# Start-up of the first projections, operand prefetch buffers, matmul order and the RMS-norm scale computation

A Trainium2 kernel in Tile, reviewed for correctness before it was run.

## The reference

~~~python
import jax, jax.numpy as jnp
from jax import lax
import numpy as np
D_MODEL = 2048
BATCH = 1
SEQ = 256
DEPTH = 2
CHUNK = 64
EXPAND = 2
D_INNER = EXPAND * D_MODEL
HEAD_DIM = 128
N_HEADS = D_INNER // HEAD_DIM
N_LEFT_CHUNKS = 8
BAND = (N_LEFT_CHUNKS + 1) * CHUNK
REL_CLIP = 256
N_REL = 2 * REL_CLIP + 1
Q_BLOCK = 128
N_A_LAYERS = DEPTH // 2
N_B_LAYERS = DEPTH - N_A_LAYERS
EPS = 1e-6
NEG_INF = -1e30
kernel_name = "yoco_chunked_relbias_forgetting_attn"
def rms_norm(x, g):
    xf = x.astype(jnp.float32)
    y = xf * lax.rsqrt(jnp.mean(xf * xf, axis=-1, keepdims=True) + EPS)
    return (y * g.astype(jnp.float32)).astype(x.dtype)
def split_heads(t):
    return t.reshape(t.shape[0], t.shape[1], N_HEADS, HEAD_DIM)
def chunked_relbias_attention(q, k, v, rel_bias):
    b, s = q.shape[0], q.shape[1]
    n_chunks = s // CHUNK
    pad = N_LEFT_CHUNKS * CHUNK
    k_pad = jnp.pad(k, ((0, 0), (pad, 0), (0, 0), (0, 0)))
    v_pad = jnp.pad(v, ((0, 0), (pad, 0), (0, 0), (0, 0)))
    qi = jnp.arange(CHUNK)[:, None]
    kj = jnp.arange(BAND)[None, :]
    rel_idx = jnp.clip(pad + qi - kj, -REL_CLIP, REL_CLIP) + REL_CLIP
    bias = rel_bias.astype(jnp.float32)[:, rel_idx]
    scale = HEAD_DIM ** -0.5
    band_pos = jnp.arange(BAND)
    def one_chunk(c):
        start = c * CHUNK
        q_c = lax.dynamic_slice_in_dim(q, start, CHUNK, axis=1)
        k_c = lax.dynamic_slice_in_dim(k_pad, start, BAND, axis=1)
        v_c = lax.dynamic_slice_in_dim(v_pad, start, BAND, axis=1)
        sc = jnp.einsum('bqhd,bkhd->bhqk', q_c, k_c).astype(jnp.float32) * scale + bias
        valid = (start + band_pos) >= pad
        sc = jnp.where(valid[None, None, None, :], sc, NEG_INF)
        p = jax.nn.softmax(sc, axis=-1).astype(v.dtype)
        return jnp.einsum('bhqk,bkhd->bqhd', p, v_c)
    out = lax.map(one_chunk, jnp.arange(n_chunks))
    return jnp.moveaxis(out, 0, 1).reshape(b, s, N_HEADS, HEAD_DIM)
def forgetting_attention(q, k, v, cum_logf_h):
    s = q.shape[1]
    scale = HEAD_DIM ** -0.5
    outs = []
    for i in range(s // Q_BLOCK):
        q0 = i * Q_BLOCK
        end = q0 + Q_BLOCK
        q_b = q[:, q0:end]
        k_b = k[:, :end]
        v_b = v[:, :end]
        sc = jnp.einsum('bqhd,bkhd->bhqk', q_b, k_b).astype(jnp.float32) * scale
        decay = cum_logf_h[:, :, q0:end, None] - cum_logf_h[:, :, None, :end]
        causal = (q0 + jnp.arange(Q_BLOCK))[:, None] >= jnp.arange(end)[None, :]
        sc = jnp.where(causal[None, None], sc + decay, NEG_INF)
        p = jax.nn.softmax(sc, axis=-1).astype(v.dtype)
        outs.append(jnp.einsum('bhqk,bkhd->bqhd', p, v_b))
    return jnp.concatenate(outs, axis=1)
def setup_inputs(seed: int = 0) -> dict:
    key = jax.random.key(seed)
    ks = jax.random.split(key, 16)
    f32 = jnp.float32
    d_scale = D_MODEL ** -0.5
    out_scale = 0.5 * D_INNER ** -0.5
    x = jax.random.normal(ks[0], (BATCH, SEQ, D_MODEL), f32)
    a_norm = 1.0 + 0.02 * jax.random.normal(ks[1], (N_A_LAYERS, D_MODEL), f32)
    a_w_in = d_scale * jax.random.normal(ks[2], (N_A_LAYERS, D_MODEL, 4 * D_INNER), f32)
    a_rel_bias = 0.1 * jax.random.normal(ks[3], (N_A_LAYERS, N_HEADS, N_REL), f32)
    a_w_out = out_scale * jax.random.normal(ks[4], (N_A_LAYERS, D_INNER, D_MODEL), f32)
    kv_norm = 1.0 + 0.02 * jax.random.normal(ks[5], (D_MODEL,), f32)
    kv_w = d_scale * jax.random.normal(ks[6], (D_MODEL, 2 * D_INNER), f32)
    f_w = d_scale * jax.random.normal(ks[7], (D_MODEL, N_HEADS), f32)
    f_b = jnp.linspace(1.0, 5.0, N_HEADS, dtype=f32) + 0.1 * jax.random.normal(ks[8], (N_HEADS,), f32)
    b_norm = 1.0 + 0.02 * jax.random.normal(ks[9], (N_B_LAYERS, D_MODEL), f32)
    b_w_in = d_scale * jax.random.normal(ks[10], (N_B_LAYERS, D_MODEL, 2 * D_INNER), f32)
    b_w_out = out_scale * jax.random.normal(ks[11], (N_B_LAYERS, D_INNER, D_MODEL), f32)
    final_norm = 1.0 + 0.02 * jax.random.normal(ks[12], (D_MODEL,), f32)
    return {"x": x, "a_norm": a_norm, "a_w_in": a_w_in, "a_rel_bias": a_rel_bias,
            "a_w_out": a_w_out, "kv_norm": kv_norm, "kv_w": kv_w, "f_w": f_w,
            "f_b": f_b, "b_norm": b_norm, "b_w_in": b_w_in, "b_w_out": b_w_out,
            "final_norm": final_norm}
def reference(x, a_norm, a_w_in, a_rel_bias, a_w_out, kv_norm, kv_w, f_w, f_b,
              b_norm, b_w_in, b_w_out, final_norm):
    b, s, _ = x.shape
    k_sh = v_sh = cum_logf_h = None
    for layer in range(DEPTH):
        if layer < N_A_LAYERS:
            h = rms_norm(x, a_norm[layer])
            q, k, v, g = jnp.split(h @ a_w_in[layer], 4, axis=-1)
            o = chunked_relbias_attention(split_heads(q), split_heads(k), split_heads(v),
                                          a_rel_bias[layer]).reshape(b, s, D_INNER)
            x = x + (o * jax.nn.silu(g)) @ a_w_out[layer]
        else:
            if layer == N_A_LAYERS:
                h_kv = rms_norm(x, kv_norm)
                k_s, v_s = jnp.split(h_kv @ kv_w, 2, axis=-1)
                k_sh, v_sh = split_heads(k_s), split_heads(v_s)
                logf = jax.nn.log_sigmoid((h_kv @ f_w + f_b).astype(jnp.float32))
                cum_logf_h = jnp.transpose(jnp.cumsum(logf, axis=1), (0, 2, 1))
            lb = layer - N_A_LAYERS
            h = rms_norm(x, b_norm[lb])
            q, g = jnp.split(h @ b_w_in[lb], 2, axis=-1)
            o = forgetting_attention(split_heads(q), k_sh, v_sh, cum_logf_h).reshape(b, s, D_INNER)
            x = x + (o * jax.nn.silu(g)) @ b_w_out[lb]
    return rms_norm(x, final_norm)
_drawn_inputs = setup_inputs
def setup_inputs(seed=0):
    import zlib
    import numpy as np
    out = dict(_drawn_inputs(seed))
    spreads = {}
    factors = {'a_norm': 8.0,
     'a_rel_bias': 8.0,
     'kv_norm': 8.0,
     'f_w': 2.932,
     'b_norm': 8.0,
     'final_norm': 2.903}
    for name, (base, spread) in spreads.items():
        noise = np.random.default_rng([zlib.crc32(name.encode()), seed]).standard_normal(out[name].shape)
        drawn = base * np.exp(spread * noise) if base else spread * noise
        out[name] = __import__('jax').numpy.asarray(drawn.astype(out[name].dtype))
    for name, factor in factors.items():
        out[name] = (out[name] * factor).astype(out[name].dtype)
    return out
~~~

## The kernel before

This version passed the check below.

~~~python
import numpy as np
from contextlib import ExitStack
import concourse.bass as bass
import concourse.tile as tile
from concourse import mybir
from concourse.masks import make_identity
from concourse._compat import with_exitstack
F32 = mybir.dt.float32
F32R = mybir.dt.float32r
BF16 = mybir.dt.bfloat16
AF = mybir.ActivationFunctionType
OP = mybir.AluOpType
AX = mybir.AxisListType
P = 128
S = 256
NT = S // P
D = 2048
DI = 4096
H = 32
DH = 128
CHUNK = 64
REL = 256
NREL = 2 * REL + 1
EPS = 1e-6
NEG = -1e30
SCALE = DH ** -0.5
KD = D // P
KI = DI // P
HG = 2
NG = H // HG
GC = HG * DH
UN = 512
KB = 2
SQ = 32
NQ = P // SQ
RAW = 3
SPLIT = 4
DEPTH = 3
LATE = 8
KEPT = 5
BIG = 8
TERMS = 8
HEAT = 9
WAIT = 8
QK_STEPS = {0: 1, 6: 1, 7: 2}
PV_STEPS = {0: 1, 6: 1, 7: 2}
B1_STEPS = {0: 1, 6: 1, 7: 2}
B2_STEPS = {0: 1, 6: 1, 7: 2}
def r32(ap):
    return ap.bitcast(F32)
@with_exitstack
def trunk(ctx, tc, x, x_t, gains, a_w_in, a_rel, a_w_out, kv_w, f_w, f_b, b_w_in, b_w_out, final_norm, out):
    nc = tc.nc
    pe, act, dve, pool, sp = nc.tensor, nc.scalar, nc.vector, nc.gpsimd, nc.sync
    const = ctx.enter_context(tc.tile_pool(name="const", bufs=1))
    big = ctx.enter_context(tc.tile_pool(name="big", bufs=16))
    stream = ctx.enter_context(tc.tile_pool(name="stream", bufs=3))
    att = ctx.enter_context(tc.tile_pool(name="att", bufs=1))
    small = ctx.enter_context(tc.tile_pool(name="small", bufs=2))
    ps_acc = ctx.enter_context(tc.tile_pool(name="ps_acc", bufs=4, space=bass.MemoryType.PSUM))
    ps_at = ctx.enter_context(tc.tile_pool(name="ps_at", bufs=4, space=bass.MemoryType.PSUM))
    dram = ctx.enter_context(tc.tile_pool(name="dram", bufs=1, space=bass.MemoryType.DRAM))
    def bank(name):
        return ps_at.tile([P, 512], F32, name=name, tag="at")
    def big_tile(shape, dt, name):
        return big.tile(shape, dt, name=name, tag="big")
    xf = x.rearrange("b (t p) d -> p (b t) d", p=P)
    of = out.rearrange("b (t p) d -> p (b t) d", p=P)
    ident = const.tile([P, P], F32, name="ident")
    make_identity(nc, ident)
    gain = const.tile([P, 3 * KD], F32, name="gain")
    act.dma_start(out=gain, in_=gains)
    def heat(n):
        z = const.tile([P, P + UN], BF16, name="zeros")
        dve.memset(z, 0.0)
        ps = bank("heat")
        for i in range(n):
            pe.matmul(ps, z[:, :P], z[:, P:], start=i == 0, stop=i == n - 1)
    heat(HEAT)
    GA, GKV, GB = 0, KD, 2 * KD
    def rstd_of(ssq, name):
        v = small.tile([P, NT], F32, name=f"v_{name}", tag="rs_v")
        dve.tensor_scalar(v, ssq, 1.0 / D, EPS, op0=OP.mult, op1=OP.add)
        sd = small.tile([P, NT], F32, name=f"sd_{name}", tag="rs_sd")
        act.activation(sd, v, AF.Sqrt)
        y = small.tile([P, NT], F32, name=f"y_{name}", tag="rs_y")
        dve.reciprocal(y, sd)
        r = const.tile([P, NT], F32, name=f"rstd_{name}")
        e = small.tile([P, NT], F32, name=f"e_{name}", tag="rs_e")
        dve.tensor_mul(e, y, y)
        dve.tensor_mul(e, e, v)
        dve.tensor_scalar(e, e, -0.5, 1.5, op0=OP.mult, op1=OP.add)
        dve.tensor_mul(r, y, e)
        hr = const.tile([P, NT], F32, name=f"half_{name}")
        dve.tensor_scalar(hr, r, 0.5, None, op0=OP.mult)
        return r, hr
    class Stat:
        def __init__(self, name, n):
            self.hi = [big_tile([P, BIG, S], F32R, name=f"{name}h{i}") for i in range(n // BIG)]
            self.lo = [big_tile([P, BIG, S], F32R, name=f"{name}l{i}") for i in range(n // BIG)]
        def h(self, k):
            return self.hi[k // BIG][:, k % BIG, :]
        def l(self, k):
            return self.lo[k // BIG][:, k % BIG, :]
    def advance(side, n=1):
        if side is not None:
            for _ in range(n):
                next(side, None)
    def finish(side):
        advance(side, 99)
    def split_x(dst, src_ps, k, g0, like=lambda v: v, by_dve=False):
        hi, lo = like(dst.h(k)), like(dst.l(k))
        gk = gain[:, g0 + k:g0 + k + 1]
        if by_dve:
            dve.tensor_scalar(hi, src_ps, gk, None, op0=OP.mult)
        else:
            act.activation(hi, src_ps, AF.Copy, scale=gk)
        dve.scalar_tensor_tensor(lo, src_ps, gk, r32(hi), op0=OP.mult, op1=OP.subtract)
    def x_to_T(src, k0, outs):
        banks = []
        for c in range(0, 4, 2):
            ps = bank(f"xT_{k0 + c}")
            for i in range(2):
                for t in range(NT):
                    pe.transpose(ps[:, i * S + t * P:i * S + (t + 1) * P],
                                 src[t][:, (c + i) * P:(c + i + 1) * P], ident)
            banks.append(ps)
        for c in range(4):
            for dst, g0 in outs:
                split_x(dst, banks[c // 2][:, c % 2 * S:(c % 2 + 1) * S], k0 + c, g0)
            yield
    done = []
    def mm3(acc, lhs, k, t, hi, lo, nk):
        ts = slice(t * P, (t + 1) * P)
        pe.matmul(acc[t], lhs.h(k)[:, ts], hi, start=k == 0, stop=False)
        pe.matmul(acc[t], lhs.h(k)[:, ts], lo, start=False, stop=False)
        done.append(pe.matmul(acc[t], lhs.l(k)[:, ts], hi, start=False, stop=k == nk - 1))
    class Feed:
        def __init__(self, todo):
            self.todo = iter(todo)
            self.ready, self.loaded = [], []
            self.splits = []
        def load(self, spec, b, first):
            raw = stream.tile([P, KB, UN], F32, name=f"{spec['name']}_raw{b}", tag="raw", bufs=RAW)
            for j in range(KB) if first else [slice(None)]:
                if first:
                    first(j)
                sp.dma_start(out=raw[:, j], in_=spec["w"][b][:, j])
            return raw
        def begin(self, first=None):
            spec, b = next(self.todo, (None, 0))
            if spec:
                self.loaded.append((spec, b, self.load(spec, b, first)))
        def prepare(self, ahead=True, parts=(slice(None),)):
            if not self.loaded:
                self.begin()
            if not self.loaded:
                return
            spec, b, raw = self.loaded.pop(0)
            nm, h = spec["name"], b - (spec["nk"] // KB - spec["late"])
            if 0 <= h < spec["kept"]:
                both = big_tile([P, 2, KB, UN], F32R, f"{nm}_keep{b}")
                hi, lo = both[:, 0], both[:, 1]
            else:
                hi = stream.tile([P, KB, UN], F32R, name=f"{nm}_hi{b}", tag="hi", bufs=SPLIT)
                lo = stream.tile([P, KB, UN], F32R, name=f"{nm}_lo{b}", tag="lo", bufs=SPLIT)
            for j in parts:
                act.activation(hi[:, j], raw[:, j], AF.Copy)
                self.splits.append(dve.tensor_sub(lo[:, j], raw[:, j], r32(hi[:, j])))
            self.ready.append((hi, lo))
            while ahead and len(self.loaded) < RAW:
                n = len(self.loaded)
                self.begin()
                if len(self.loaded) == n:
                    break
        def fill(self):
            while len(self.ready) <= DEPTH:
                n = len(self.ready)
                self.prepare()
                if len(self.ready) == n:
                    break
        def get(self):
            self.fill()
            return self.ready.pop(0)
    def spec(name, w, nk, late=0, kept=0):
        return dict(name=name, w=w, nk=nk, late=late, kept=kept)
    def whole(spec):
        return [(spec, b) for b in range(spec["nk"] // KB)]
    qkvg, todo = [], []
    for g in range(NG):
        qkvg.append(spec(f"aqk{g}", a_w_in[2 * g], KD))
        qkvg.append(spec(f"avg{g}", a_w_in[2 * g + 1], KD))
    ao = [spec(f"ao{u}", a_w_out[u], KI) for u in range(4)]
    for sp_ in qkvg + ao:
        todo += whole(sp_)
    for g in range(NG):
        qkvg.append(spec(f"bqg{g}", b_w_in[g], KD))
        qkvg.append(spec(f"bkv{g}", kv_w[g], KD))
    bo = [spec(f"bo{u}", b_w_out[u], KI, LATE if u == 3 else 0, KEPT if u == 3 else 0) for u in range(4)]
    for sp_ in qkvg[2 * NG:]:
        todo += whole(sp_)
    ao_order = [i for sp_ in ao for i in whole(sp_)]
    bo_order = [i for sp_ in bo for i in whole(sp_)]
    bo_order.insert(KI // KB + WAIT, bo_order.pop(KI // KB - 1))
    todo += bo_order
    feed = Feed(todo)
    order = iter(qkvg)
    class Unit:
        def __init__(self, lhs, sp_):
            self.lhs, self.nk, self.late = lhs, sp_["nk"], sp_["late"]
            self.acc = [ps_acc.tile([P, UN], F32, name=f"{sp_['name']}_acc{t}", tag="acc") for t in range(NT)]
            self.held, self.left = [], self.nk // KB
        def step(self, b):
            hi, lo = feed.get()
            hold = b >= self.nk // KB - self.late
            if hold:
                self.held.append((b, hi, lo))
            for j in range(KB):
                for t in range(1 if hold else NT):
                    mm3(self.acc, self.lhs, b * KB + j, t, hi[:, j], lo[:, j], self.nk)
            self.left -= 1
            if not self.left:
                for b, hi, lo in self.held:
                    for j in range(KB):
                        mm3(self.acc, self.lhs, b * KB + j, 1, hi[:, j], lo[:, j], self.nk)
    def unit(lhs):
        u = Unit(lhs, next(order))
        for b in range(u.nk // KB):
            u.step(b)
            yield u.acc
    def project(lhs, order, begun, closed, sides):
        units = {}
        for sp_, b in order:
            u = int(sp_["name"][-1])
            if u not in units:
                units[u] = Unit(lhs, sp_)
            units[u].step(b)
            begun(u, b)
            for side, steps in sides:
                if steps:
                    steps[0] -= 1
                    while steps and steps[0] <= 0:
                        next(side, None)
                        steps.pop(0)
            if not units[u].left:
                more = closed(u, units[u].acc)
                if more:
                    sides.append(more)
        for side, _ in sides:
            finish(side)
    def turn(src, n, name):
        y = att.tile([P, NQ, n, SQ], F32, name=f"{name}Y", tag="Y")
        dve.transpose(y, src.rearrange("p n (j u) -> p j n u", u=SQ))
        z = att.tile([P, NQ, n, SQ], F32, name=f"{name}Z", tag="Z")
        for i in range(NQ):
            for j in range(NQ):
                pool.dma_start(out=z[j * SQ:(j + 1) * SQ, i], in_=y[i * SQ:(i + 1) * SQ, j])
        return z
    def evac_scaled(acc, c0, c1, rs, dst):
        for t in range(NT):
            act.activation(dst[:, t], acc[t][:, c0:c1], AF.Copy, scale=rs[:, t:t + 1])
    def split(srcs, tag):
        n, nt = len(srcs), srcs[0].shape[1]
        hi = att.tile([P, n, nt * P], F32R, name=f"{tag}h", tag=f"{tag}h")
        lo = att.tile([P, n, nt * P], F32R, name=f"{tag}l", tag=f"{tag}l")
        for k, src in enumerate(srcs):
            h, l = (v[:, k].rearrange("p (t i u) -> p t i u", t=nt, u=SQ) for v in (hi, lo))
            act.activation(h, src, AF.Copy)
            dve.tensor_sub(l, src, r32(h))
        return hi, lo
    def dot3(out_, a, b, start=True, stop=True):
        pe.matmul(out_, a[0], b[0], start=start, stop=False)
        pe.matmul(out_, a[0], b[1], start=False, stop=False)
        pe.matmul(out_, a[1], b[0], start=False, stop=stop)
    def attention(g, biases, qk, vg, half, ocat):
        z = turn(qk.rearrange("p t (c d) -> p (t c) d", d=DH), NT * 2 * HG, "qk")
        bias1, bias0 = biases()
        qkT = z.rearrange("p i (t c) u -> p c t i u", t=NT)
        yield
        kh, kl = split([qkT[:, HG + i] for i in range(HG)], "wide")
        qh, ql = split([qkT[:, i, 1:] for i in range(HG)], "q1")
        q0 = att.tile([P, HG, P], F32, name="q0", tag="oT")
        act.activation(q0.rearrange("p h (i u) -> p h i u", u=SQ),
                       qkT[:, :HG, 0], AF.Copy)
        yield
        s1p = bank("s1p")[:, :].rearrange("p (i s) -> p i s", i=HG)
        s0p = bank("s0p")[:, :HG * P].rearrange("p (i s) -> p i s", i=HG)
        for i in range(HG):
            dot3(s1p[:, i], (qh[:, i], ql[:, i]), (kh[:, i], kl[:, i]))
        for i in range(HG):
            pe.matmul(s0p[:, i], q0[:, i], qkT[:, HG + i, 0], start=True, stop=True)
        NB = 1 + NT
        sg = att.tile([P, HG * NB + NT * HG, P], F32, name="sg", tag="R")
        sv = sg[:, :HG * NB].rearrange("p (i c) k -> p i (c k)", i=HG)
        nm = small.tile([P, NT, HG], F32, name="nm")
        sm = small.tile([P, NT, HG], F32, name="sm")
        for t, sp_, s_, bias in ((1, s1p, sv[:, :, P:], bias1), (0, s0p, sv[:, :, :P], bias0)):
            dve.scalar_tensor_tensor(s_, sp_, SCALE, bias, op0=OP.mult, op1=OP.add)
            dve.tensor_reduce(nm[:, t], s_, axis=AX.X, op=OP.max, negate=True)
            for i in range(HG):
                act.activation(s_[:, i], s_[:, i], AF.Exp, bias=nm[:, t, i:i + 1],
                               accum_out=sm[:, t, i:i + 1])
            if t:
                yield
        yield
        c = small.tile([P, NT, HG], F32, name="csc")
        dve.reciprocal(c, sm)
        dve.tensor_mul(c, c, half[:, :, None].to_broadcast([P, NT, HG]))
        (vh, vl, v1), gs = vg()
        for t in range(NT):
            for i in range(HG):
                act.activation(sg[:, HG * NB + t * HG + i], gs[:, t, i * DH:(i + 1) * DH], AF.Copy,
                               scale=c[:, t, i:i + 1])
        z = turn(sg, HG * NB + NT * HG, "sg")
        pT = z[:, :, :HG * NB].rearrange("p i (h c) u -> p h c i u", h=HG)
        gT = z[:, :, HG * NB:].rearrange("p i (t h) u -> p h t i u", t=NT)
        yield
        ph, pl = split([pT[:, i, :NT] for i in range(HG)], "wide")
        yield
        op = bank("op").rearrange("p (i s) -> p i s", i=HG)
        for i in range(HG):
            cols = slice(i * DH, (i + 1) * DH)
            dot3(op[:, i], (vh[:, cols], vl[:, cols]), (ph[:, i], pl[:, i]), i == 0, False)
        for i in range(HG):
            pe.matmul(op[:, i, P:], v1[:, i * DH:(i + 1) * DH], pT[:, i, NT], start=False, stop=i == HG - 1)
        yield
        oT = att.tile([P, HG, S], F32, name="oT", tag="oT")
        for i in range(HG):
            dve.tensor_mul(*(v[:, i].rearrange("p (t i u) -> p t i u", t=NT, u=SQ) for v in (oT, op)), gT[:, i])
        h0 = g * HG
        hi = ocat.hi[h0 // BIG][:, h0 % BIG:h0 % BIG + HG, :]
        lo = ocat.lo[h0 // BIG][:, h0 % BIG:h0 % BIG + HG, :]
        act.activation(hi, oT, AF.Copy)
        dve.tensor_sub(lo, oT, r32(hi))
        yield
    def v_split(acc, c0, rs):
        hi = att.tile([P, GC], F32R, name="vh")
        lo = att.tile([P, GC], F32R, name="vl")
        v1 = att.tile([P, GC], F32, name="v1")
        src = acc[0][:, c0:c0 + GC]
        act.activation(hi, src, AF.Copy, scale=rs[:, 0:1])
        dve.scalar_tensor_tensor(lo, src, rs[:, 0:1], r32(hi), op0=OP.mult, op1=OP.subtract)
        act.activation(v1, acc[1][:, c0:c0 + GC], AF.Copy, scale=rs[:, 1:2])
        return hi, lo, v1
    def rows(n, name):
        return att.tile([P, NT, n], F32, name=name, tag="R")
    def gate_from(acc, c0, half):
        gs = att.tile([P, NT, GC], F32, name="gs")
        for t in range(NT):
            th = gs[:, t]
            act.activation(th, acc[t][:, c0:c0 + GC], AF.Tanh, scale=half[:, t:t + 1])
            dve.scalar_tensor_tensor(gs[:, t], th, 1.0, acc[t][:, c0:c0 + GC], op0=OP.add, op1=OP.mult)
        return gs
    xT = Stat("xT", KD)
    xr = [big_tile([P, BIG, S], F32, name=f"xr{i}") for i in range(KD // BIG)]
    xs = [big_tile([P, D], F32, name=f"x{t}") for t in range(NT)]
    ssq = const.tile([P, NT, 4], F32, name="ssq")
    def load_xT(k0, k1):
        sp.dma_start(out=xr[k0 // BIG][:, k0 % BIG:k0 % BIG + k1 - k0], in_=x_t[:, k0:k1])
    def split_xT(k0, k1, by_dve=False):
        for k in range(k0, k1):
            split_x(xT, xr[k // BIG][:, k % BIG], k, GA, by_dve=by_dve)
    def norm_a():
        junk = att.tile([P, UN], F32, name="junk", tag="tb")
        for q in range(4):
            cs = slice(q * UN, (q + 1) * UN)
            for t in range(NT):
                dve.scalar_tensor_tensor(junk, xs[t][:, cs], 1.0, xs[t][:, cs],
                                         op0=OP.mult, op1=OP.mult, accum_out=ssq[:, t, q:q + 1])
        tot = const.tile([P, NT], F32, name="tot")
        dve.tensor_reduce(tot, ssq, axis=AX.X, op=OP.add)
        return rstd_of(tot, "a")
    def first():
        for k in range(4, KD, 2):
            split_xT(k, k + 2)
            if k < 8:
                sp.dma_start(out=xs[k // 2 - 2], in_=xf[:, k // 2 - 2])
            if k == KD - 2:
                rs.extend(norm_a())
            yield
    def halves():
        yield 0
        split_xT(1, 2, True)
        yield 1
    load_xT(0, 1)
    feed.begin(lambda j: load_xT(1, 2) if j else None)
    load_xT(2, 4)
    feed.begin()
    split_xT(0, 1, True)
    feed.prepare(False, halves())
    load_xT(4, 6)
    feed.begin()
    split_xT(2, 4)
    feed.prepare(False)
    load_xT(6, 8)
    feed.begin()
    feed.prepare(False)
    load_xT(8, 12)
    feed.begin()
    load_xT(12, 16)
    feed.prepare()
    rs = []
    ahead = first()
    oA = Stat("oA", KI)
    def side_a(g, accs):
        tb = att.tile([P, HG, S], F32, name="tb", tag="tb")
        for lo_, hi_, c0 in ((0, CHUNK, CHUNK), (CHUNK, P, 0)):
            sp.dma_start(out=tb[lo_:hi_, :, c0:], in_=bass.AP(
                tensor=a_rel.tensor, offset=a_rel.offset + g * HG * NREL + REL + 1 - P + lo_ + c0,
                ap=[[1, hi_ - lo_], [NREL, HG], [1, S - c0]]))
        def biases():
            pool.memset(tb[:CHUNK, :, :CHUNK], NEG)
            return tb[:, :, ::-1], tb[:, :, P - 1::-1]
        qk = rows(UN, "qk")
        evac_scaled(accs["qk"], 0, UN, rsA, qk)
        yield
        def vg():
            return accs["v"], accs["g"]
        yield from attention(g, biases, qk, vg, halfA, oA)
    def close_vg(accs):
        accs["v"] = v_split(accs["vg"], 0, rsA)
        accs["g"] = gate_from(accs["vg"], GC, halfA)
    def drive(gen, side, steps, hook=(None, None)):
        acc = None
        for i, acc in enumerate(gen):
            advance(side, steps.get(i, 0))
            if i == hook[0]:
                hook[1]()
        return acc
    prev = None
    for g in range(NG):
        accs = {}
        accs["qk"] = drive(unit(xT),
                           prev if g else ahead, PV_STEPS if g else {i: 1 for i in range(7)})
        if g == 0:
            finish(ahead)
            rsA, halfA = rs
        finish(prev)
        prev = side_a(g, accs)
        advance(prev)
        accs["vg"] = drive(unit(xT), prev, QK_STEPS)
        close_vg(accs)
    x1d = dram.tile([P, NT, D], F32, name="x1d")
    ssq1 = const.tile([P, NT, 4], F32, name="ssq1")
    xkv = Stat("xkv", KD)
    xb = Stat("xb", KD)
    def x1_to_T(xin, u):
        z = turn(xin.rearrange("p t (c d) -> p (t c) d", d=P), NT * 4, "xin")
        xinT = z.rearrange("p i (t c) u -> p c t i u", t=NT)
        yield
        for i in range(4):
            for dst, g0 in ((xb, GB), (xkv, GKV)):
                for t in range(NT):
                    split_x(dst, xinT[:, i, t], u * 4 + i, g0,
                            lambda v: v[:, t * P:(t + 1) * P].rearrange("p (i u) -> p i u", u=SQ))
            yield
    xins = {}
    def load_xin(src, u):
        xins[u] = att.tile([P, NT, UN], F32, name="xin", tag="R")
        sp.dma_start(out=xins[u], in_=src[:, :, u * UN:(u + 1) * UN])
    def ao_begun(u, b):
        if b == 11:
            load_xin(xf, u)
    def ao_closed(u, acc):
        cs, xin = slice(u * UN, (u + 1) * UN), xins.pop(u)
        for t in range(NT):
            dve.tensor_add(xin[:, t], acc[t], xin[:, t])
            sp.dma_start(out=x1d[:, t, cs], in_=xin[:, t])
        more = None
        if u < 3:
            more = x1_to_T(xin, u)
            next(more)
        else:
            finish(x_to_T([xin[:, t] for t in range(NT)], u * 4, [(xb, GB), (xkv, GKV)]))
        for t in range(NT):
            act.activation(att.tile([P, UN], F32, name="junk", tag="tb"), xin[:, t], AF.Square,
                           accum_out=ssq1[:, t, u:u + 1])
        return more and (more, [7, 1, 1, 1])
    project(oA, ao_order, ao_begun, ao_closed, [(prev, [1, 7, 1, 1])])
    tot1 = const.tile([P, NT], F32, name="tot1")
    dve.tensor_reduce(tot1, ssq1, axis=AX.X, op=OP.add)
    rsB, halfB = rstd_of(tot1, "b")
    fw = att.tile([P, KD, H], F32, name="fw", tag="tb")
    sp.dma_start(out=fw, in_=f_w.rearrange("(k p) h -> p k h", p=P))
    fwp = att.tile([P, KD, 2, H], F32R, name="fwp", tag="R")
    act.activation(fwp[:, :, 0], fw, AF.Copy)
    dve.tensor_sub(fwp[:, :, 1], fw, r32(fwp[:, :, 0]))
    fb = const.tile([P, H], F32, name="fb")
    sp.dma_start(out=fb, in_=bass.AP(tensor=f_b.tensor, offset=f_b.offset, ap=[[0, P], [1, H]]))
    cum = const.tile([P, NT, H], F32, name="cum")
    cumd = dram.tile([H, S], F32, name="cumd")
    def forget():
        zp = bank("zp")[:2 * H, :S]
        for k in range(KD):
            both = fwp[:, k].rearrange("p a h -> p (a h)")
            pe.matmul(zp, both, xkv.h(k), start=k == 0, stop=False)
            pe.matmul(zp, both, xkv.l(k), start=False, stop=k == KD - 1)
        cTs = const.tile([2 * H, S], F32, name="cTs")
        act.activation(cTs, zp, AF.Copy)
        zT = cTs[:H]
        yield
        ps = bank("fps")
        for t in range(NT):
            pe.transpose(ps[:, t * 2 * H:(t + 1) * 2 * H], cTs[:, t * P:(t + 1) * P], ident[:2 * H, :2 * H])
        n = NT * H
        wt = att.tile([P, 6, n], F32, name="f_work", tag="tb")
        w = {nm: wt[:, i] for i, nm in enumerate(("z", "a", "e", "s", "s2", "q"))}
        w["l"] = const.tile([P, n], F32, name="f_l")
        parts = ps[:, :2 * n].rearrange("p (t a h) -> p a t h", t=NT, h=H)
        high = w["a"].rearrange("p (t h) -> p t h", t=NT)
        dve.tensor_copy(high, parts[:, 0])
        dve.tensor_add(high, high, parts[:, 1])
        for t in range(NT):
            dve.scalar_tensor_tensor(w["z"][:, t * H:(t + 1) * H], w["a"][:, t * H:(t + 1) * H],
                                     rsB[:, t:t + 1], fb, op0=OP.mult, op1=OP.add)
        dve.scalar_tensor_tensor(w["a"], w["z"], -1.0, w["z"], op0=OP.mult, op1=OP.max)
        act.activation(w["e"], w["a"], AF.Exp, scale=-1.0)
        dve.tensor_scalar(w["s2"], w["e"], 2.0, None, op0=OP.add)
        dve.reciprocal(w["s"], w["s2"])
        dve.tensor_mul(w["s"], w["s"], w["e"])
        dve.tensor_mul(w["s2"], w["s"], w["s"])
        dve.tensor_scalar(w["q"], w["s2"], 1.0 / (2 * TERMS + 1), None, op0=OP.mult)
        for i in range(TERMS - 1, 0, -1):
            dve.scalar_tensor_tensor(w["q"], w["q"], 1.0 / (2 * i + 1), w["s2"], op0=OP.add, op1=OP.mult)
        dve.scalar_tensor_tensor(w["q"], w["q"], 1.0, w["s"], op0=OP.add, op1=OP.mult)
        dve.tensor_scalar(w["a"], w["z"], 0.0, None, op0=OP.min)
        dve.scalar_tensor_tensor(w["l"], w["q"], -2.0, w["a"], op0=OP.mult, op1=OP.add)
        yield
        triu = att.tile([P, P], F32, name="triu", tag="vh")
        pool.memset(triu, 1.0)
        pool.affine_select(out=triu, in_=triu, compare_op=OP.is_ge, fill=0.0, base=0,
                           pattern=[[1, P]], channel_multiplier=-1)
        ones = att.tile([P, P], F32, name="ones", tag="vl")
        pool.memset(ones, 1.0)
        cp = bank("cp")
        for t in range(NT):
            for c in range(t + 1):
                pe.matmul(cp[:, t * H:(t + 1) * H], triu if c == t else ones, w["l"][:, c * H:(c + 1) * H],
                          start=c == 0, stop=c == t)
        dve.tensor_copy(cum, cp[:, :n].rearrange("p (t h) -> p t h", t=NT))
        yield
        cT = bank("cT")
        for t in range(NT):
            pe.transpose(cT[:H, t * P:(t + 1) * P], cum[:, t], ident)
        dve.tensor_copy(zT, cT[:H, :S])
        sp.dma_start(out=cumd, in_=zT)
        yield
    oB = Stat("oB", KI)
    def side_b(g, accs):
        cb = att.tile([P, HG, S], F32, name="cb", tag="tb")
        sp.dma_start(out=cb, in_=bass.AP(tensor=cumd.tensor, offset=cumd.offset + g * HG * S,
                                           ap=[[0, P], [S, HG], [1, S]]))
        def biases():
            d0 = att.tile([P, HG, P], F32, name="d0")
            for i in range(HG):
                h = g * HG + i
                act.activation(d0[:, i], cb[:, i, :P], AF.Identity, bias=cum[:, 0, h:h + 1], scale=-1.0)
                act.activation(cb[:, i], cb[:, i], AF.Identity, bias=cum[:, 1, h:h + 1], scale=-1.0)
            for ap in (cb[:, :, P:], d0):
                pool.affine_select(out=ap, in_=ap, compare_op=OP.is_ge, fill=NEG, base=0,
                                   pattern=[[0, HG], [-1, P]], channel_multiplier=1)
            return cb, d0
        qk, gs = accs["q"]
        evac_scaled(accs["kv"], 0, GC, rsB, qk[:, :, GC:])
        v = v_split(accs["kv"], GC, rsB)
        yield
        yield from attention(g, biases, qk, lambda: (v, gs), halfB, oB)
    def open_b(accs):
        qk = rows(UN, "qk")
        evac_scaled(accs["qg"], 0, GC, rsB, qk[:, :, :GC])
        accs["q"] = qk, gate_from(accs["qg"], GC, halfB)
    prev = None
    fg = forget()
    for g in range(NG):
        accs = {}
        accs["qg"] = drive(unit(xb), prev, B1_STEPS)
        accs["kv"] = drive(unit(xkv), prev if g else fg, B2_STEPS if g else {1: 1, 2: 1, 4: 1, 6: 1},
                           (2, lambda: open_b(accs)))
        finish(prev)
        prev = side_b(g, accs)
        advance(prev, 1)
    gfin = big_tile([P, D], F32, name="gfin")
    sp.dma_start(out=gfin, in_=bass.AP(tensor=final_norm.tensor, offset=final_norm.offset, ap=[[0, P], [1, D]]))
    ssq2 = const.tile([P, NT, 4], F32, name="ssq2")
    xg = [big_tile([P, D], F32, name=f"xg{t}") for t in range(NT)]
    def residual(acc, xin, u, t):
        cs = slice(u * UN, (u + 1) * UN)
        dve.tensor_add(xin[:, t], acc[t], xin[:, t])
        act.activation(att.tile([P, UN], F32, name="junk", tag="tb"), xin[:, t], AF.Square,
                       accum_out=ssq2[:, t, u:u + 1])
        dve.scalar_tensor_tensor(xg[t][:, cs], xin[:, t], -0.5, gfin[:, cs], op0=OP.mult, op1=OP.mult)
    part = const.tile([P, NT], F32, name="part")
    def norm_head():
        dve.tensor_reduce(part, ssq2[:, :, :3], axis=AX.X, op=OP.add)
        dve.tensor_scalar(part, part, 1.0 / D, EPS, op0=OP.mult, op1=OP.add)
    def finish_tile(t):
        w = small.tile([P, 5], F32, name=f"fin{t}", tag="fin")
        v, sd, y, e, r = (w[:, i:i + 1] for i in range(5))
        dve.tensor_scalar(v, ssq2[:, t, 3:4], 1.0 / D, part[:, t:t + 1], op0=OP.mult, op1=OP.add)
        act.activation(sd, v, AF.Sqrt)
        dve.reciprocal(y, sd)
        dve.scalar_tensor_tensor(e, y, v, y, op0=OP.mult, op1=OP.mult)
        dve.scalar_tensor_tensor(r, e, -3.0, y, op0=OP.add, op1=OP.mult)
        for u in range(4):
            cs = slice(u * UN, (u + 1) * UN)
            if u % 2:
                act.activation(xg[t][:, cs], xg[t][:, cs], AF.Copy, scale=r)
            else:
                dve.tensor_scalar(xg[t][:, cs], xg[t][:, cs], r, None, op0=OP.mult)
            (act if u % 2 else sp).dma_start(out=of[:, t, cs], in_=xg[t][:, cs])
    def bo_begun(u, b):
        if b == (11 if u else 14):
            load_xin(x1d, u)
    def bo_closed(u, acc):
        xin = xins.pop(u)
        for t in range(NT):
            residual(acc, xin, u, t)
            if u == 2 and t == 1:
                norm_head()
            if u == 3:
                finish_tile(t)
    project(oB, bo_order, bo_begun, bo_closed, [(prev, [1, 6, 1, 1, 1, 7, 1, 1])])
_INS = ["x", "x_t", "gains", "a_w_in", "a_rel_bias", "a_w_out", "kv_w", "f_w", "f_b", "b_w_in", "b_w_out",
        "final_norm"]
def _units(w, starts):
    k = w.shape[0] // P
    out = []
    for parts in starts:
        n = UN // len(parts)
        cols = np.concatenate([w[:, c:c + n] for c in parts], axis=1)
        out.append(cols.reshape(k // KB, KB, P, UN).transpose(0, 2, 1, 3))
    return np.ascontiguousarray(np.stack(out))
def kernel(**inputs):
    import concourse.bacc as bacc
    from concourse.bass_utils import run_bass_kernel_spmd
    given = {n: np.asarray(a) for n, a in inputs.items()}
    for name in ("a_norm", "a_w_in", "a_rel_bias", "a_w_out", "b_norm", "b_w_in", "b_w_out"):
        given[name] = given[name].reshape(given[name].shape[1:])
    norms = np.stack([given[n].reshape(KD, P) for n in ("a_norm", "kv_norm", "b_norm")])
    given["gains"] = norms.transpose(2, 0, 1).reshape(P, 3 * KD)
    given["x_t"] = given["x"].reshape(S, KD, P).transpose(2, 1, 0)
    pairs = [[i * DI + g * GC, (i + 1) * DI + g * GC] for g in range(NG) for i in (0, 2)]
    given["a_w_in"] = _units(given["a_w_in"], pairs)
    for name in ("kv_w", "b_w_in"):
        given[name] = _units(given[name], pairs[::2])
    for name in ("a_w_out", "b_w_out"):
        given[name] = _units(given[name], [[u * UN] for u in range(4)])
    nc = bacc.Bacc("TRN2", target_bir_lowering=False, num_devices=1)
    arrays, args = {}, []
    for name in _INS:
        a = np.ascontiguousarray(given[name])
        arrays[f"in_{name}"] = a
        args.append(nc.dram_tensor(f"in_{name}", a.shape, mybir.dt.from_np(a.dtype), kind="ExternalInput").ap())
    o = nc.dram_tensor("out_0", (1, S, D), F32, kind="ExternalOutput").ap()
    with tile.TileContext(nc) as tc:
        trunk(tc, *args, o)
    r = run_bass_kernel_spmd(nc, [arrays], core_ids=[0])
    return r.results[0]["out_0"]
~~~

## The change

The start of the kernel is limited by the arrival of weights and of the transposed input, so the first two projection units are woven together. Each early slice of x then feeds two units, and two borrowed big buffers give the first four weight blocks landing space of their own. The transposed input is staged in attention buffers that are idle at that point, and each slice is loaded and split next to the weight block that needs it. The reciprocal square root of every norm moves to a short power computation on GpSimd, which drops the Sqrt activation and its refinement step.

~~~diff
--- before.py
+++ after.py
@@ -36,8 +36,12 @@
 RAW = 3
 SPLIT = 4
 DEPTH = 3
 LATE = 8
+XS_STEPS = (3, 5)
+NORM_STEPS = (5, 6, 7)
+EXTRA = 2
+WOVEN = [(0, 0), (1, 0), (0, 1), (1, 1)] + [(0, b) for b in range(2, 8)]
 KEPT = 5
 BIG = 8
 TERMS = 8
 HEAT = 9
@@ -77,23 +81,17 @@
         for i in range(n):
             pe.matmul(ps, z[:, :P], z[:, P:], start=i == 0, stop=i == n - 1)
     heat(HEAT)
     GA, GKV, GB = 0, KD, 2 * KD
+    power = const.tile([P, NT], F32, name="power")
+    pool.memset(power, -0.5)
     def rstd_of(ssq, name):
         v = small.tile([P, NT], F32, name=f"v_{name}", tag="rs_v")
-        dve.tensor_scalar(v, ssq, 1.0 / D, EPS, op0=OP.mult, op1=OP.add)
-        sd = small.tile([P, NT], F32, name=f"sd_{name}", tag="rs_sd")
-        act.activation(sd, v, AF.Sqrt)
-        y = small.tile([P, NT], F32, name=f"y_{name}", tag="rs_y")
-        dve.reciprocal(y, sd)
+        pool.tensor_scalar(v, ssq, 1.0 / D, EPS, op0=OP.mult, op1=OP.add)
         r = const.tile([P, NT], F32, name=f"rstd_{name}")
-        e = small.tile([P, NT], F32, name=f"e_{name}", tag="rs_e")
-        dve.tensor_mul(e, y, y)
-        dve.tensor_mul(e, e, v)
-        dve.tensor_scalar(e, e, -0.5, 1.5, op0=OP.mult, op1=OP.add)
-        dve.tensor_mul(r, y, e)
+        pool.tensor_tensor(r, v, power, op=OP.pow)
         hr = const.tile([P, NT], F32, name=f"half_{name}")
-        dve.tensor_scalar(hr, r, 0.5, None, op0=OP.mult)
+        pool.tensor_scalar(hr, r, 0.5, None, op0=OP.mult)
         return r, hr
     class Stat:
         def __init__(self, name, n):
             self.hi = [big_tile([P, BIG, S], F32R, name=f"{name}h{i}") for i in range(n // BIG)]
@@ -128,36 +126,48 @@
         for c in range(4):
             for dst, g0 in outs:
                 split_x(dst, banks[c // 2][:, c % 2 * S:(c % 2 + 1) * S], k0 + c, g0)
             yield
-    done = []
-    def mm3(acc, lhs, k, t, hi, lo, nk):
-        ts = slice(t * P, (t + 1) * P)
-        pe.matmul(acc[t], lhs.h(k)[:, ts], hi, start=k == 0, stop=False)
-        pe.matmul(acc[t], lhs.h(k)[:, ts], lo, start=False, stop=False)
-        done.append(pe.matmul(acc[t], lhs.l(k)[:, ts], hi, start=False, stop=k == nk - 1))
+    def mm3(acc, lhs, k, ts, hi, lo, nk):
+        parts = [(lhs.h(k), hi), (lhs.h(k), lo), (lhs.l(k), hi)]
+        steps = [(t, i) for t in ts for i in range(3)]
+        if k < KB:
+            steps = [(t, i) for i in (0, 2, 1) for t in ts]
+        for t, i in steps:
+            x, w = parts[i]
+            pe.matmul(acc[t], x[:, t * P:(t + 1) * P], w,
+                      start=k == 0 and i == 0, stop=k == nk - 1 and i == 2)
     class Feed:
         def __init__(self, todo):
             self.todo = iter(todo)
             self.ready, self.loaded = [], []
             self.splits = []
+            self.also, self.early = {}, []
         def load(self, spec, b, first):
-            raw = stream.tile([P, KB, UN], F32, name=f"{spec['name']}_raw{b}", tag="raw", bufs=RAW)
+            if self.early:
+                raw = self.early.pop(0)
+            else:
+                raw = stream.tile([P, KB, UN], F32, name=f"{spec['name']}_raw{b}", tag="raw", bufs=RAW)
             for j in range(KB) if first else [slice(None)]:
                 if first:
                     first(j)
                 sp.dma_start(out=raw[:, j], in_=spec["w"][b][:, j])
             return raw
         def begin(self, first=None):
             spec, b = next(self.todo, (None, 0))
             if spec:
-                self.loaded.append((spec, b, self.load(spec, b, first)))
+                load, split = self.also.get((spec["name"], b), (None, None))
+                if load:
+                    load()
+                self.loaded.append((spec, b, self.load(spec, b, first), split))
         def prepare(self, ahead=True, parts=(slice(None),)):
             if not self.loaded:
                 self.begin()
             if not self.loaded:
                 return
-            spec, b, raw = self.loaded.pop(0)
+            spec, b, raw, also = self.loaded.pop(0)
+            if also:
+                also()
             nm, h = spec["name"], b - (spec["nk"] // KB - spec["late"])
             if 0 <= h < spec["kept"]:
                 both = big_tile([P, 2, KB, UN], F32R, f"{nm}_keep{b}")
                 hi, lo = both[:, 0], both[:, 1]
@@ -185,14 +195,16 @@
     def spec(name, w, nk, late=0, kept=0):
         return dict(name=name, w=w, nk=nk, late=late, kept=kept)
     def whole(spec):
         return [(spec, b) for b in range(spec["nk"] // KB)]
-    qkvg, todo = [], []
+    qkvg = []
     for g in range(NG):
         qkvg.append(spec(f"aqk{g}", a_w_in[2 * g], KD))
         qkvg.append(spec(f"avg{g}", a_w_in[2 * g + 1], KD))
+    woven = [(qkvg[u], b) for u, b in WOVEN]
+    todo = woven + [i for i in whole(qkvg[1]) if i not in woven]
     ao = [spec(f"ao{u}", a_w_out[u], KI) for u in range(4)]
-    for sp_ in qkvg + ao:
+    for sp_ in qkvg[2:] + ao:
         todo += whole(sp_)
     for g in range(NG):
         qkvg.append(spec(f"bqg{g}", b_w_in[g], KD))
         qkvg.append(spec(f"bkv{g}", kv_w[g], KD))
@@ -215,18 +227,18 @@
             hold = b >= self.nk // KB - self.late
             if hold:
                 self.held.append((b, hi, lo))
             for j in range(KB):
-                for t in range(1 if hold else NT):
-                    mm3(self.acc, self.lhs, b * KB + j, t, hi[:, j], lo[:, j], self.nk)
+                mm3(self.acc, self.lhs, b * KB + j, range(1 if hold else NT), hi[:, j], lo[:, j], self.nk)
             self.left -= 1
             if not self.left:
                 for b, hi, lo in self.held:
                     for j in range(KB):
-                        mm3(self.acc, self.lhs, b * KB + j, 1, hi[:, j], lo[:, j], self.nk)
+                        mm3(self.acc, self.lhs, b * KB + j, [1], hi[:, j], lo[:, j], self.nk)
     def unit(lhs):
-        u = Unit(lhs, next(order))
-        for b in range(u.nk // KB):
+        yield from rest(Unit(lhs, next(order)))
+    def rest(u):
+        for b in range(u.nk // KB - u.left, u.nk // KB):
             u.step(b)
             yield u.acc
     def project(lhs, order, begun, closed, sides):
         units = {}
@@ -350,58 +362,49 @@
             th = gs[:, t]
             act.activation(th, acc[t][:, c0:c0 + GC], AF.Tanh, scale=half[:, t:t + 1])
             dve.scalar_tensor_tensor(gs[:, t], th, 1.0, acc[t][:, c0:c0 + GC], op0=OP.add, op1=OP.mult)
         return gs
+    for i in range(EXTRA):
+        both = big_tile([P, 2, KB, UN], F32, name=f"early{i}")
+        feed.early += [both[:, 0], both[:, 1]]
     xT = Stat("xT", KD)
-    xr = [big_tile([P, BIG, S], F32, name=f"xr{i}") for i in range(KD // BIG)]
+    xr, homes = {}, ["wideh", "widel", "oT", "gs", "R", "Y", "Z", "wideh"]
     xs = [big_tile([P, D], F32, name=f"x{t}") for t in range(NT)]
     ssq = const.tile([P, NT, 4], F32, name="ssq")
     def load_xT(k0, k1):
-        sp.dma_start(out=xr[k0 // BIG][:, k0 % BIG:k0 % BIG + k1 - k0], in_=x_t[:, k0:k1])
+        if k0 % KB == 0:
+            xr[k0 // KB] = att.tile([P, KB, S], F32, name=f"xr{k0}", tag=homes[k0 // KB])
+        sp.dma_start(out=xr[k0 // KB][:, k0 % KB:k0 % KB + k1 - k0], in_=x_t[:, k0:k1])
     def split_xT(k0, k1, by_dve=False):
         for k in range(k0, k1):
-            split_x(xT, xr[k // BIG][:, k % BIG], k, GA, by_dve=by_dve)
+            split_x(xT, xr[k // KB][:, k % KB], k, GA, by_dve=by_dve)
     def norm_a():
         junk = att.tile([P, UN], F32, name="junk", tag="tb")
-        for q in range(4):
-            cs = slice(q * UN, (q + 1) * UN)
-            for t in range(NT):
+        for t in range(NT):
+            for q in range(4):
+                cs = slice(q * UN, (q + 1) * UN)
                 dve.scalar_tensor_tensor(junk, xs[t][:, cs], 1.0, xs[t][:, cs],
                                          op0=OP.mult, op1=OP.mult, accum_out=ssq[:, t, q:q + 1])
+            yield
         tot = const.tile([P, NT], F32, name="tot")
         dve.tensor_reduce(tot, ssq, axis=AX.X, op=OP.add)
-        return rstd_of(tot, "a")
-    def first():
-        for k in range(4, KD, 2):
-            split_xT(k, k + 2)
-            if k < 8:
-                sp.dma_start(out=xs[k // 2 - 2], in_=xf[:, k // 2 - 2])
-            if k == KD - 2:
-                rs.extend(norm_a())
-            yield
+        rs.extend(rstd_of(tot, "a"))
+        yield
     def halves():
-        yield 0
-        split_xT(1, 2, True)
-        yield 1
+        for j in range(KB):
+            split_xT(j, j + 1, True)
+            yield j
+    for i in range(1, KD // KB):
+        feed.also[qkvg[0]["name"], i] = (lambda k=i * KB: load_xT(k, k + KB),
+                                         lambda k=i * KB: split_xT(k, k + KB))
     load_xT(0, 1)
     feed.begin(lambda j: load_xT(1, 2) if j else None)
-    load_xT(2, 4)
-    feed.begin()
-    split_xT(0, 1, True)
     feed.prepare(False, halves())
-    load_xT(4, 6)
-    feed.begin()
-    split_xT(2, 4)
-    feed.prepare(False)
-    load_xT(6, 8)
-    feed.begin()
-    feed.prepare(False)
-    load_xT(8, 12)
-    feed.begin()
-    load_xT(12, 16)
-    feed.prepare()
-    rs = []
-    ahead = first()
+    for _ in range(2 * EXTRA - 1):
+        feed.begin()
+        feed.prepare(False)
+    for _ in range(RAW):
+        feed.begin()
     oA = Stat("oA", KI)
     def side_a(g, accs):
         tb = att.tile([P, HG, S], F32, name="tb", tag="tb")
         for lo_, hi_, c0 in ((0, CHUNK, CHUNK), (CHUNK, P, 0)):
@@ -426,20 +429,32 @@
             advance(side, steps.get(i, 0))
             if i == hook[0]:
                 hook[1]()
         return acc
-    prev = None
+    def woven_units():
+        us = [Unit(xT, next(order)) for _ in range(2)]
+        norm = norm_a()
+        for i, (u, b) in enumerate(WOVEN):
+            us[u].step(b)
+            if i in XS_STEPS:
+                sp.dma_start(out=xs[XS_STEPS.index(i)], in_=xf[:, XS_STEPS.index(i)])
+            if i in NORM_STEPS:
+                next(norm, None)
+        finish(norm)
+        return us
+    rs, prev = [], None
     for g in range(NG):
         accs = {}
-        accs["qk"] = drive(unit(xT),
-                           prev if g else ahead, PV_STEPS if g else {i: 1 for i in range(7)})
-        if g == 0:
-            finish(ahead)
+        if g:
+            accs["qk"], vg = drive(unit(xT), prev, PV_STEPS), unit(xT)
+        else:
+            first, second = woven_units()
             rsA, halfA = rs
+            accs["qk"], vg = first.acc, rest(second)
         finish(prev)
         prev = side_a(g, accs)
         advance(prev)
-        accs["vg"] = drive(unit(xT), prev, QK_STEPS)
+        accs["vg"] = drive(vg, prev, QK_STEPS if g else {0: 1, 4: 1, 5: 2})
         close_vg(accs)
     x1d = dram.tile([P, NT, D], F32, name="x1d")
     ssq1 = const.tile([P, NT, 4], F32, name="ssq1")
     xkv = Stat("xkv", KD)
@@ -587,21 +602,18 @@
         cs = slice(u * UN, (u + 1) * UN)
         dve.tensor_add(xin[:, t], acc[t], xin[:, t])
         act.activation(att.tile([P, UN], F32, name="junk", tag="tb"), xin[:, t], AF.Square,
                        accum_out=ssq2[:, t, u:u + 1])
-        dve.scalar_tensor_tensor(xg[t][:, cs], xin[:, t], -0.5, gfin[:, cs], op0=OP.mult, op1=OP.mult)
+        dve.scalar_tensor_tensor(xg[t][:, cs], xin[:, t], D ** 0.5, gfin[:, cs], op0=OP.mult, op1=OP.mult)
     part = const.tile([P, NT], F32, name="part")
     def norm_head():
         dve.tensor_reduce(part, ssq2[:, :, :3], axis=AX.X, op=OP.add)
-        dve.tensor_scalar(part, part, 1.0 / D, EPS, op0=OP.mult, op1=OP.add)
+        dve.tensor_scalar(part, part, D * EPS, None, op0=OP.add)
     def finish_tile(t):
-        w = small.tile([P, 5], F32, name=f"fin{t}", tag="fin")
-        v, sd, y, e, r = (w[:, i:i + 1] for i in range(5))
-        dve.tensor_scalar(v, ssq2[:, t, 3:4], 1.0 / D, part[:, t:t + 1], op0=OP.mult, op1=OP.add)
-        act.activation(sd, v, AF.Sqrt)
-        dve.reciprocal(y, sd)
-        dve.scalar_tensor_tensor(e, y, v, y, op0=OP.mult, op1=OP.mult)
-        dve.scalar_tensor_tensor(r, e, -3.0, y, op0=OP.add, op1=OP.mult)
+        w = small.tile([P, 2], F32, name=f"fin{t}", tag="fin")
+        v, r = w[:, :1], w[:, 1:]
+        pool.tensor_scalar(v, ssq2[:, t, 3:4], part[:, t:t + 1], None, op0=OP.add)
+        pool.tensor_tensor(r, v, power[:, :1], op=OP.pow)
         for u in range(4):
             cs = slice(u * UN, (u + 1) * UN)
             if u % 2:
                 act.activation(xg[t][:, cs], xg[t][:, cs], AF.Copy, scale=r)
~~~

## The check

The check is the build for the chip, then a run in the instruction-level simulator with its race detector on. The run must end, and the outputs must be finite and agree with the reference within bounds. The ways it can end:

A. it passes
B. a data race: two accesses to the same memory (SBUF, PSUM or DRAM) that nothing orders, a PSUM bank conflict among them
C. a semaphore race: a wait that different increments can meet, or an increment or clear that is not ordered with a wait and can change what the wait sees
D. deadlock or hang: instructions wait on each other for ever, whether the build finds the cycle, the simulator stops, or the run times out
E. NaN or inf turns up in an output or on the way
F. wrong values: finite, but they differ from the reference by more than the check allows
G. a read of memory that was never written or still holds another tile's data, or an access out of bounds
H. the build refuses the kernel: no space, an operand or instruction that the hardware rules do not allow, or a check of the builder such as low-precision accumulation
I. the chip stops the program with an error

## The review, before the run

**Feed order against consumers.** `WOVEN` holds ten blocks, and `todo` continues with blocks 2 to 7 of unit 1. The test `i not in woven` compares tuples that hold dicts. Identity or the differing `name` decides each comparison before any AP is compared.

Start-up prepares (0,0), (1,0), (0,1), (1,1) and begins (0,2), (0,3), (0,4). Step i of `woven_units` takes item i in that same order. `rest(second)` resumes at `8 - 6 = 2`, which matches the tail of `todo`. `next(order)` is called twice there, and `unit` stays lazy, so later specs line up.

**xT availability.** Block (0,b) carries `split_xT(2b, 2b+2)` in its prepare, before its own step. Unit 1 block 1 follows (0,1) and blocks 2 to 7 follow all of unit 0. `halves()` splits k=0 and k=1 before each half of the first block. Every matmul therefore reads slices written earlier in code.

**Big slots (16).** Two early tiles, four for `xT`, two `xs` and eight for `oA` make 16. `xkv` and `xb` need eight, and early, `xs` and `xT` release eight. An early tile is 2·2·512·4 = 8192 bytes, the same as the other big tiles.

**Stream slots.** The four early halves take the first four loads, so the three further begins fill exactly `RAW = 3`. Four prepared pairs fill `SPLIT = 4`. The fifth pair is traced after step 0's matmuls, which free its slot. No cycle appears.

**Borrowed attention slots.** Each `xr` tile is 2 KB, and no borrowed tag is smaller: `wideh`, `widel`, `oT` and `gs` are 2 KB, while `R`, `Y` and `Z` reach 5 KB. `xr[7]` reuses `wideh` after `xr[0]`, whose readers are traced in the first prepare.

By step 9, 13 items are prepared, so all `xr` reads precede the first `qk`, `Y`, `Z` or `wideh` use by attention. `junk` on `tb` ends before `side_a` loads `tb`.

**PSUM.** Two units hold four accumulators and `ps_acc` has four one-bank slots. Group 1's `qk` needs two, freed by `evac_scaled` of group 0, which is traced first. In `mm3`, the k<2 order is hi·hi for both t, then lo·hi, then hi·lo. `start` falls only on k=0, i=0, and `stop` on k=nk-1, i=2, which still runs last there because k<2 never equals nk-1. Held blocks have k≥16 and keep the old order.

**Side steps.** Group 0's `{0: 1, 4: 1, 5: 2}` gives four advances over six steps, the same total as `QK_STEPS`. `vg()` is reached only after `close_vg`.

**Norm order.** `xs[0]` is loaded at step 3 and read at 5; `xs[1]` is loaded at 5 and read at 6; the third `next` extends `rs` at 7. `rs` is bound before the loop calls `woven_units`.

**Numerics.** `rstd_of` gives (ssq/D + EPS)^-0.5 on positive values. At the end, v = ssq + D·EPS, so r = rstd/√D, and `xg` now carries `D ** 0.5` in place of the earlier -0.5 against -2y. The product is x·g·rstd.

**Cross-engine order.** `part`, `ssq2`, `v`, `r` and `power` are all tile accesses, so their semaphores are generated. GpSimd reads only SBUF here, as the Trainium skill's PSUM page requires. Each Q7 core works on its own partitions in the chained Pool operations, so the stale read across cores described on the skill's GPSIMD page does not arise.

**Space.** `power` adds one tiny tile, while three double-buffered small tags disappear and `fin` shrinks.

**Least trust.** `pool.tensor_tensor(r, v, power, op=OP.pow)` is an ALU operation new to this kernel, and nothing shown states that GpSimd accepts it. The choice of GpSimd and a tensor exponent looks made to suit an engine restriction. A refusal would come from the build; an inaccurate power would give wrong values, but the bases are ordinary positive floats.

Chances: A 87%, B 2%, C 1%, D 2%, E 1%, F 2%, G 1%, H 3%, I 1%.

Forecast: A.

## The result

The version passed the check. It also gave the right result on a Trainium2 chip.

## Why

The pass settles the least trusted place first. `pool.tensor_tensor(r, v, power, op=OP.pow)` was accepted by the build, ran in the simulator and gave right results on the chip. The bases are a mean square plus EPS, or a sum of squares plus D·EPS, so they are positive; no page or tool text shown speaks to this operation on GpSimd beyond that result. How accurate the power is in isolation was not shown, only that the outputs stayed within bounds.

**Scale of the last norm.** `norm_head` adds `D * EPS` and `finish_tile` adds the fourth sum, so v is D times the old v and r is rstd/√D. `residual` now multiplies by `D ** 0.5`, which cancels it. The old factor -0.5 belonged to r = (e − 3)·y, which is −2 rstd. Leaving -0.5 would have given outputs of wrong sign and scale (not run). Dropping the D in `D * EPS` would change v by at most about one part in a million where the mean square is 1 or more, which the check would probably not notice (not run).

**Matmul order.** For k < 2 the code uses `for i in (0, 2, 1) for t in ts`, so i = 0 comes first and carries `start` at k = 0. Had another product come before it, the later start matmul would have overwritten that product, by the Trainium skill's PSUM page (not run). `stop` needs k = nk − 1, which never meets k < KB. Each accumulator is a full 2 KiB bank, so the two woven units cannot clear each other's bits.

**Accumulator slots.** Two units with two tiles each take all four `ps_acc` slots. The next group's qk unit needs two, and `evac_scaled` for group 0 stands earlier in the code through `advance(prev)`.

**Feed order.** Start-up prepares four blocks, equal to `SPLIT`. The fifth is prepared in step 1's `get`, after step 0's matmuls are traced. The first four raw buffers are the early halves and the next three fill `RAW`. Later loads follow the splits that free their buffers.

**xT.** The `also` entries attach the load and the split of slices 2b and 2b+1 to block b of unit 0 for b from 1 to 7, block 0's stand in the start-up code itself, and preparation runs ahead of steps. A `WOVEN` that ran unit 1 through its blocks first would read slices from 2 on before any writer (not run).

**Borrowed buffers.** Each `xr` tile is 2 KB on a tag of at least that size. `xr[7]` follows `xr[0]` on `wideh`, and the latter's readers lie in the first prepare. All eight are split before `side_a` starts. The sixteen big slots suffice for early, xT, xs and oA even with no release; the later xkv and xb need eight, which those first three groups give back.

**Side generator.** `rest(second)` yields six times, and `{0: 1, 4: 1, 5: 2}` keeps four advances within them. `vg()` is only reached after `close_vg`.

No run leaves any part out, so none of these places was isolated. No timing is shown either, so whether the start became faster is open.

## On a chip

A simulator pass alone leaves open whether GpSimd's power has the same accuracy on silicon. The chained Pool operations stay within the same partitions by the code, and here the chip run was right. Nothing shown gives the power's accuracy on the chip.

## The review in hindsight

The forecast of a pass was right. The deciding steps were the counts: four prepared pairs against `SPLIT = 4`, three begins against `RAW = 3`, four accumulators against four `ps_acc` slots, and "v = ssq + D·EPS, so r = rstd/√D" against the new `D ** 0.5`.

It named `op=OP.pow` on GpSimd as the place that deserved the least trust and kept some chance on a build refusal, since no line could close that suspicion. The run closed it.

One detail is stricter than needed. The review rests the xT order on unit 1 block 1 following (0,1), but four items are prepared before step 0, so swapping those two would still put the splits ahead of the step.

## What to carry to other kernels

When a start-up order is woven from several units, count prepared items against every ring at the moment each step is traced, and check that each slice's writer is attached to a block prepared before its first reader. When a norm's constant factors are moved, multiply out every factor along the path; a missing eps factor can be too small for a check to see. When products of one accumulation group are reordered, confirm that the start flag stays on the first matmul issued and the stop on the last.
